# A change to a kernel

A Trainium2 kernel in raw Bass. Each change is traced through the code before it is run; then its result is given, and at the end why.

## The inputs

From the reference program:

~~~python
D_MODEL = 1024
BATCH = 1
SEQ = 256
DEPTH = 2
PLE_DIM = 256
NORM_EPS = 1e-6
MASK_VALUE = -1e30
SWA_Q_HEADS = 8
SWA_KV_HEADS = 2
SWA_HEAD_DIM = 64
SWA_WINDOW = 128
ROT_DIM = SWA_HEAD_DIM // 4
ROPE_THETA = 500000.0
GLA_HEADS = 4
GLA_DK = 64
GLA_DV = 128
GLA_GATE_RANK = 16
GLA_GATE_NORM = 16.0
GLA_CHUNK = 64
GDN_HEADS = 4
GDN_DK = 128
GDN_DV = 128
GDN_CONV = 4
GDN_CHUNK = 64
N_BRANCH = 3
N_GROUPS = 4
EXPERTS_PER_GROUP = 8
N_EXPERTS = N_GROUPS * EXPERTS_PER_GROUP
EXPERT_FF = 512
TOP_K = 2
MOE_BLOCK = 128
SWA_Q = SWA_Q_HEADS * SWA_HEAD_DIM
SWA_KV = SWA_KV_HEADS * SWA_HEAD_DIM
GLA_K = GLA_HEADS * GLA_DK
GLA_V = GLA_HEADS * GLA_DV
GDN_K = GDN_HEADS * GDN_DK
GDN_V = GDN_HEADS * GDN_DV
GDN_QKV = 2 * GDN_K + GDN_V
IN_SPLITS = (SWA_Q, SWA_KV, SWA_KV,
             GLA_K, GLA_K, GLA_V, GLA_GATE_RANK, GLA_V,
             GDN_QKV, GDN_HEADS, GDN_HEADS, GDN_V,
             N_BRANCH * D_MODEL)
IN_DIM = sum(IN_SPLITS)
~~~

The reference program's inputs, by name, type and shape:

~~~text
x: float32 [1, 256, 1024]
p: float32 [2, 1, 256, 256]
positions: int32 [1, 256]
attn_norm: float32 [2, 1024]
w_in: float32 [2, 1024, 7448]
q_norm: float32 [2, 64]
k_norm: float32 [2, 64]
sinks: float32 [2, 8]
gla_wa2: float32 [2, 16, 256]
gla_ba: float32 [2, 256]
gla_norm: float32 [2, 128]
gdn_conv: float32 [2, 4, 1536]
gdn_a_log: float32 [2, 4]
gdn_dt_bias: float32 [2, 4]
gdn_norm: float32 [2, 128]
w_br_a: float32 [2, 512, 1024]
w_br_b: float32 [2, 512, 1024]
w_br_c: float32 [2, 512, 1024]
w_o: float32 [2, 1024, 1024]
ffn_norm: float32 [2, 1024]
w_coarse: float32 [2, 1024, 4]
b_coarse: float32 [2, 4]
w_fine: float32 [2, 1024, 32]
b_fine: float32 [2, 32]
w_gate_e: float32 [2, 32, 1024, 512]
w_up_e: float32 [2, 32, 1024, 512]
w_down_e: float32 [2, 32, 512, 1024]
ple_norm: float32 [2, 1024]
w_ple_gate: float32 [2, 1024, 1024]
w_ple: float32 [2, 256, 1024]
~~~

## The kernel

This version passes the check below. Parts that the changes do not touch are left out, as marked.

~~~python
from contextlib import ExitStack
import numpy as np
import concourse.bass as bass
from concourse import mybir
F32 = mybir.dt.float32
I32 = mybir.dt.int32
ALU = mybir.AluOpType
ACT = mybir.ActivationFunctionType
AX = mybir.AxisListType
P = 128
D = 1024
SEQ = 256
T = SEQ // P
KT = D // P
EPS = 1e-6
BIG = 1e30
HEADS_A, KV_A, HD_A = 8, 2, 64
QK_A = (HEADS_A + KV_A) * HD_A
ROT = HD_A // 4
HALF = ROT // 2
H = 4
DK_B = 64
CHUNK = 64
RANK = 16
E = 32
GROUPS = 4
PER_GROUP = E // GROUPS
FF = 512
FT = FF // P
CAP = 32
TILES = P // CAP
FIRST_PASS = E // TILES
OVERFLOW = 16
UNITS = E + OVERFLOW
ROUNDS_LIMIT = FIRST_PASS + OVERFLOW // TILES
PLE = 256
SLOT = 8 * 520
C_AQ, C_AK, C_BQ, C_BK, C_BV, C_LR, C_BR = 0, 512, 768, 1024, 1280, 1792, 1808
C_CQKV, C_BETA, C_CG, C_GATE = 2320, 3856, 3864, 4376
STATIC = [
# ... lines 41 to 50 left out
 J_GA0, J_WA, J_GA1, J_WO0, J_WO1, J_ROUTER, J_PG0, J_PG1, J_PLE) = range(24)
BEFORE_MOE = J_ROUTER + 1
NS = len(STATIC)
# ... lines 54 to 56 left out
LEVELS = 6
FIRST_TABLES = ("ident", "eps", "eps4", "one")
# ... lines 59 to 82 left out
    at, off, parts = {}, 0, []
    for name, a in sorted(t.items(), key=lambda item: item[0] not in FIRST_TABLES):
        at[name] = (off, a.shape[1])
# ... lines 86 to 88 left out
TABLE_AT, TABLES = _tables()
FIRST_N = sum(TABLE_AT[name][1] for name in FIRST_TABLES)
INV_FREQ = np.float32(1.0) / np.float32(500000.0) ** (np.arange(0, ROT, 2, dtype=np.float32) / np.float32(ROT))
ROWS = {"qk_gain": QK_A, "gla_norm": 128, "gdn_norm": 128, "sinks": HEADS_A, "dt_bias": H, "a_log": H,
# ... lines 93 to 97 left out
ROW_N = _o
COLS = {"attn_norm": KT, "ffn_norm": KT, "ple_norm": KT, "conv": 48}
# ... lines 100 to 103 left out
COL_N = _o
class Signal:
    def __init__(self, sem, per):
        self.sem, self.per = sem, per
    def at(self, layer, k):
        return layer * self.per + k
def build(nc, a):
    with ExitStack() as ctx:
        _build(nc, a, ctx)
def _build(nc, a, ctx):
    L_N = a["x_layers"]
    def sb(name, shape, dt=F32):
        return ctx.enter_context(nc.sbuf_tensor(name, shape, dt))
    def signal(name, per=1):
        return Signal(ctx.enter_context(nc.semaphore(name)), per)
# ... lines 119 to 126 left out
    hT = sb("hT", [P, KT, SEQ])
# ... lines 128 to 130 left out
    work = sb("work", [P, 3 * SLOT + 16384])
    ps = ctx.enter_context(nc.psum_tensor("ps", [P, 8, 512], F32))
    class Arena:
        def __init__(self, ap):
            self.ap, self.off, self.size = ap, 0, ap.shape[1]
        def take(self, *dims, at=None):
            n = int(np.prod(dims))
            off = self.off if at is None else at
            if at is None:
                self.off += n
            assert off + n <= self.size, (off + n, self.size)
            v = self.ap[:, off:off + n]
            if len(dims) == 2:
                return v.rearrange("p (a b) -> p a b", a=dims[0])
            if len(dims) == 3:
                return v.rearrange("p (a b c) -> p a b c", a=dims[0], b=dims[1])
            return v
    A = Arena(work[:, 3 * SLOT:])
    scratch = Arena(work[:, 0:3 * SLOT])
    def table(name):
        o, n = TABLE_AT[name]
        return tab[:, o:o + n]
    def row(name):
        o, n = ROW_AT[name]
        return rows[:, o:o + n]
    def col(name):
        o, n = COL_AT[name]
        return cols[:, o:o + n]
    ident = table("ident")
    causal, after = table("causal"), table("after")
    ct = A.take(T, 1536)
    kT_c = A.take(4, SEQ)
    kbT_c = A.take(4, SEQ)
    qT_c = A.take(4, SEQ)
    qdT_c = A.take(4, SEQ)
    cg = A.take(T, 512)
    br = A.take(T, 512)
    bt = A.take(T, 1024)
    aq = A.take(T, 768)
    yT = A.take(4, SEQ)
    tmpA = A.take(T, 512)
    tmpk = scratch.take(T, 512)
    kg = scratch.take(T, 512)
    kd = scratch.take(T, 512)
    decT = scratch.take(T, 4, P)
    AT = scratch.take(T, 4, P)
    lower = scratch.take(T, 4, P)
    X = scratch.take(T, 4, P)
    XT = scratch.take(T, 4, P)
    Pm = scratch.take(T, 4, P)
    attG = scratch.take(T, 4, P)
# ... lines 182 to 189 left out
    def in_h(i):
        return h_flat[:, 512 * i:512 * (i + 1)].rearrange("p (t n) -> p t n", t=T)
    eb, enb, ea = in_h(0), in_h(1), in_h(2)
    qe, ke, kdb = eb, enb, ea
    Sb = scratch.take(3, 2, 256, at=4 * 1024)
    dum = scratch.take(2, 256, at=4 * 1024 + 1536)
    qeT = scratch.take(2, SEQ, at=6 * 1024)
    keT = scratch.take(2, SEQ, at=6 * 1024 + 512)
    attB = scratch.take(T, 4, P, at=8 * 1024)
    y_of = [scratch.take(T, 512, at=at) for at in (0, 7 * 1024, 0)]
    sq_of = [scratch.take(T, 512, at=at) for at in (1024, 2 * 1024)]
    merged = scratch.take(T, D, at=9 * 1024)
    kswap = scratch.take(T, P, at=11 * 1024)
    kTa = scratch.take(SEQ, at=11 * 1024 + 256)
    kTb = scratch.take(SEQ, at=11 * 1024 + 512)
    scores = A.take(HEADS_A, 3 * P, at=0)
    pT = A.take(24, P, at=3072)
    qT_a = qdT_c
    QUAD = TILES * 1024
    def in_slot(c):
        return work[:, c * QUAD:(c + 1) * QUAD].rearrange("p (j k n) -> p j k n", j=TILES, k=2)
    def down_slot(k):
        at = work[:, 4 * QUAD:5 * QUAD] if k == 0 else ring[:, k - 1, 0:QUAD]
        return at.rearrange("p (j n) -> p j n", j=TILES)
    M = Arena(work[:, 5 * QUAD:])
    sel = M.take(T, TILES, CAP)
    selw = M.take(T, TILES, CAP)
    selwT = M.take(SEQ)
    xgT = M.take(KT, P)
    sig = M.take(FF)
    act_h = M.take(FF)
    hgT = M.take(FT, P)
    ye = M.take(D)
    lg = M.take(T, 36)
    oh_g = M.take(T, GROUPS)
    msk_g = M.take(T, GROUPS)
    fm = M.take(T, E)
    tmpe = M.take(T, E)
# ... lines 228 to 234 left out
    more = M.take(E, SEQ // CAP - 1)
    over_n = M.take(E)
    cum_a = M.take(E)
    cum_b = M.take(E)
    over_total = M.take(1)
    over_rounds = M.take(1)
    quarter = M.take(4)
    unit_off = M.take(OVERFLOW)
    row_f = M.take(64)
    pin = M.take(T, PLE)
    pinT = act_h.rearrange("p (k n) -> p k n", k=2)
    gtmp = xgT.rearrange("p k n -> p (k n)").rearrange("p (t n) -> p t n", t=T)
    hT_flat = hT.rearrange("p k n -> p (k n)")
    unit_of = hT_flat[:, 0:OVERFLOW * E].rearrange("p (v e) -> p v e", v=OVERFLOW)
    unit_lo = hT_flat[:, OVERFLOW * E:2 * OVERFLOW * E].rearrange("p (v e) -> p v e", v=OVERFLOW)
    unit_x = hT_flat[:, 2 * OVERFLOW * E:4 * OVERFLOW * E].rearrange("p (t v e) -> p t v e", t=T, v=OVERFLOW)
    tbl = sb("tbl", [1, L_N * 64], I32)
    base_f = sb("base_f", [P, 1])
    so = [0]
    def sm(*dims):
        n = int(np.prod(dims))
        v = small[:, so[0]:so[0] + n]
        so[0] += n
        assert so[0] <= 512
        if len(dims) == 2:
            return v.rearrange("p (a b) -> p a b", a=dims[0])
        if len(dims) == 3:
            return v.rearrange("p (a b c) -> p a b c", a=dims[0], b=dims[1])
        return v
# ... lines 264 to 304 left out
    s_static_used = signal("static_chunk_used", NS)
# ... lines 306 to 355 left out
    s_gt_p = signal("merge_products", 9)
    s_gt_e = signal("merge_gate_tanhs", 12)
    s_mg = signal("merge_added", 12)
# ... lines 359 to 373 left out
    s_tra_p = signal("swa_transposed")
    s_tra = signal("swa_transposed_taken")
    s_sc_p = signal("scores_products", T)
    s_sc = signal("scores_masked", T)
    s_sx = signal("scores_centered")
    s_pe = signal("probs_ready")
    s_pt_p = signal("probs_transposed", 6)
    s_pt = signal("probs_taken", 6)
    s_pv = signal("pv_products", T)
    s_mT_p = signal("merged_transposed", 4)
    s_mT = signal("merged_taken", 4)
    s_wo = signal("wo_products", 2)
    s_x = signal("x_updated", 2 * T)
    s_rt = signal("router_exp_args", 2)
    s_rte = signal("router_exps", 2)
    s_ch = signal("chosen_ready")
    s_pos_p = signal("positions_summed")
    s_tbl = signal("rounds_planned")
    s_units = signal("overflow_units_planned")
    s_init = signal("moe_zeroed")
# ... lines 394 to 416 left out
    BEFORE, ROUNDS_AT, LAST = UNITS, UNITS + 1, UNITS + 2
    def plan(eng, L, at, lo, hi):
        return eng.value_load(tbl[0:1, bass.ds(L * 64 + at, 1)], min_val=lo, max_val=hi)
    block = ctx.enter_context(nc.Block())
    def slot_view(j):
        name, c0, n = STATIC[j]
        kt = {"w_br_a": 4, "w_br_b": 4, "w_br_c": 4, "w_ple": 2}.get(name, KT)
        return ring[:, j % 3, 0:kt * n].rearrange("p (k n) -> p k n", k=kt)
    def chunk_used(L, j):
        return L * NS + 3 + j + 1
    def slot_loaded(L, j):
        return 16 * (L * (NS // 3) + j // 3 + 1)
    @block.sync
    def _(sp):
        sp.dma_start(posi[:, :], a["positions"].rearrange("(t p) -> p t", p=P),
                     allow_slow_non_contiguous=True).then_inc(s_posi.sem, 16)
        sp.dma_start(x[:, :, :], a["x"].rearrange("(t p) d -> p t d", p=P)).then_inc(s_x0.sem, 16)
        sp.dma_start(tab[:, 0:FIRST_N], a["tables"][:, 0:FIRST_N]).then_inc(s_tab0.sem, 16)
        w_gate = a["w_gate_e"].rearrange("l e (p k) n -> (l e) p (k n)", k=KT)
        w_up = a["w_up_e"].rearrange("l e (p k) n -> (l e) p (k n)", k=KT)
        w_down = a["w_down_e"].rearrange("l e (p k) n -> (l e) p (k n)", k=FT)
        def one(ap, i):
            return ap[bass.ds(i, 1)]
        with sp.Fori(0, L_N) as L:
            sp.wait_ge(s_par_used.sem, s_par_used.at(L, 1))
            sp.dma_start(cols[:, :], one(a["cols"], L).rearrange("l p n -> (l p) n")).then_inc(s_par.sem, 16)
            sp.dma_start(rows[:, :], one(a["rows"], L).rearrange("l n -> (l n)").partition_broadcast(P)
                         ).then_inc(s_par.sem, 16)
            sp.dma_start(wa2[:, :], one(a["wa2"], L).rearrange("l k n -> (l k) n")).then_inc(s_par.sem, 16)
            def load_static(j):
                name, c0, n = STATIC[j]
                kt = slot_view(j).shape[1]
                src = one(a[name], L)[:, :, c0:c0 + n].rearrange("l (p k) n -> (l p) k n", k=kt)
                sp.dma_start(slot_view(j), src).then_inc(s_slot[j % 3].sem, 16)
            for j in range(BEFORE_MOE):
                if j != J_AQ:
                    sp.wait_ge(s_static_used.sem, chunk_used(L, j - 2 if j == J_BK else j - 3))
                load_static(j)
            def load_quarters(matrix, experts, c, place, signal_):
                for j in range(TILES):
                    src = one(matrix, experts[j])[:, :, c * 1024:(c + 1) * 1024].rearrange("l p n -> (l p) n")
                    sp.dma_start(place[:, j], src).then_inc(signal_.sem, 16)
            def in_place(c):
                return in_slot(c).rearrange("p j k n -> p j (k n)")
            def load_in(matrix, experts, c):
                load_quarters(matrix, experts, c, in_place(c), s_in[c])
            def load_down(experts, k):
                load_quarters(w_down, experts, k, down_slot(k), s_dn[k])
            first = [L * E + j for j in range(TILES)]
            sp.wait_ge(s_mT.sem, s_mT.at(L, 4))
            for c in range(4):
                load_in(w_gate, first, c)
            load_down(first, 0)
            for c in range(3):
                sp.wait_ge(s_static_used.sem, chunk_used(L, BEFORE_MOE + c - 3))
                load_down(first, c + 1)
            sp.wait_ge(s_tbl.sem, L + 1)
            base = plan(sp, L, BEFORE, 0, 4096)
            n_rounds = plan(sp, L, ROUNDS_AT, FIRST_PASS, ROUNDS_LIMIT)
            for c in range(4):
                sp.wait_ge(s_in_used.sem, 8 * base + (c + 1))
                if c == 3:
                    sp.wait_ge(s_units.sem, L + 1)
                load_in(w_up, first, c)
            with sp.Fori(0, n_rounds - 1) as g:
                prev = base + g
                experts = [L * E + plan(sp, L, 4 * g + (4 + j), 0, E - 1) for j in range(TILES)]
                for c in range(4):
                    sp.wait_ge(s_in_used.sem, 8 * prev + (c + 5))
                    load_in(w_gate, experts, c)
                for c in range(4):
                    sp.wait_ge(s_in_used.sem, 8 * prev + (c + 9))
                    load_in(w_up, experts, c)
                for k in range(FT):
                    sp.wait_ge(s_dn_used.sem, 4 * prev + (k + 1))
                    load_down(experts, k)
            last = plan(sp, L, LAST, FIRST_PASS - 1, 4096)
            for j in (J_PG0, J_PLE, J_PG1):
                sp.wait_ge(s_dn_used.sem, 4 * last + (j - J_PG0 + 2))
                load_static(j)
        for t in range(T):
            sp.wait_ge(s_pg.sem, 4 * L_N + 2 * t + 2)
            sp.dma_start(a["out"].rearrange("(t p) d -> p t d", p=P)[:, t, :], x[:, t, :]).then_inc(s_out.sem, 16)
        sp.wait_ge(s_out.sem, 16 * T)
    @block.gpsimd
    def _(pool):
# ... lines 503 to 506 left out
        with pool.Fori(0, L_N) as L:
            for l in range(LEVELS):
                for t in range(T):
# ... lines 510 to 515 left out
                    pool.tensor_tensor(lower[:, t], AT[:, t],
                                       table(f"level{l}").unsqueeze(1).broadcast_to([P, 4, P]),
                                       ALU.mult).then_inc(s_lv.sem, 1)
            pool.wait_ge(s_wo.sem, s_wo.at(L, 1))
            pool.dma_start(pin, a["p"][bass.ds(L, 1)].rearrange("l (t p) n -> p (l t) n", p=P)
                           ).then_inc(s_pin.sem, 16)
# ... lines 522 to 524 left out
    def _(pe):
        mm = nc.tensor.matmul
        tr = nc.tensor.transpose
# ... lines 528 to 532 left out
        with pe.Fori(0, L_N) as L:
            def h_block(t, k):
                return h[:, t, k * P:(k + 1) * P]
            def x_block(t, k):
                return x[:, t, k:D:KT]
            def transpose_tile(n, block, t):
                for q in range(2):
                    for k in range(4):
                        last = tr(ps[:, 4 + 2 * t + q, k * P:(k + 1) * P], block(t, 4 * q + k), ident)
                    last.then_inc(s_hTp.sem, 1)
            def token_major(j, t, bank, c0, n, at=0):
                w = slot_view(j)
                for k in range(w.shape[1]):
                    last = mm(ps[:, bank, at:at + n], hT[:, k, t * P:(t + 1) * P], w[:, k, c0:c0 + n],
                              start=(k == 0), stop=(k == w.shape[1] - 1))
                return last
            def need(j):
                pe.wait_ge(s_slot[j % 3].sem, slot_loaded(L, j))
# ... lines 551 to 554 left out
            def channel_group(g):
                need(J_CQ + g)
                w = slot_view(J_CQ + g)
                if g == 2:
                    pe.wait_ge(s_conv_y.sem, s_conv_y.at(L, 1))
                for m in range(4):
                    b = (0 if g % 2 == 0 else 6) + m // 2
                    for k in range(KT):
                        last = mm(ps[:, b, (m % 2) * SEQ:(m % 2 + 1) * SEQ], w[:, k, m * P:(m + 1) * P],
                                  hT[:, k, :], start=(k == 0), stop=(k == KT - 1))
                last.then_inc(s_static_used.sem, 1)
            def conv_transposes(g):
                pe.wait_ge(s_conv_s.sem, s_conv_s.at(L, g + 1))
                if g:
                    pe.wait_ge(s_ct.sem, s_ct.at(L, g))
                for t in range(T):
                    for m in range(4):
                        last = tr(ps[:, 2 + t, m * P:(m + 1) * P], conv_y[:, m, t * P:(t + 1) * P], ident)
                last.then_inc(s_ct_p.sem, 1)
# ... lines 574 to 612 left out
            def c_transposes(i, src, b, ready):
                ready()
                for t in range(T):
                    for hh in range(H):
                        last = tr(ps[:, b + t, hh * P:(hh + 1) * P], src[:, t, hh * P:(hh + 1) * P], ident)
                last.then_inc(s_trc_p.sem, 1)
            def k_ready():
                pe.wait_ge(s_kqn.sem, L + 1)
                pe.wait_ge(s_pj_act.sem, s_pj_act.at(L, 1))
                pe.wait_ge(s_G.sem, s_G.at(L, 2))
            c_transposes(0, ct[:, :, 512:1024], 6, k_ready)
            def kb_ready():
                pe.wait_ge(s_kb.sem, L + 1)
                pe.wait_ge(s_pj_dve.sem, s_pj_dve.at(L, 2))
# ... lines 627 to 630 left out
            def q_ready():
                pe.wait_ge(s_trc.sem, s_trc.at(L, 1))
# ... lines 633 to 647 left out
            def qd_ready():
                pe.wait_ge(s_qd.sem, L + 1)
            c_transposes(3, ct[:, :, 0:512], 6, qd_ready)
            units = [(J_BK, 0), (J_BK, 1), (J_AQ, 0), (J_AQ, 1)]
            def unit(i):
                j, t = units[i]
                if t == 0:
                    need(j)
                    pe.wait_ge(s_pj_act.sem, s_pj_act.at(L, 2 + i // 2))
                last = token_major(j, t, t, 0, 512)
                if t == 1:
                    last.then_inc(s_static_used.sem, 1)
# ... lines 660 to 730 left out
            def gla_state_product(n):
                t, r = n // 2, CHUNK * (n % 2)
                b = 1 - n % 2
                if n == 2:
                    pe.wait_ge(s_Sb.sem, s_Sb.at(L, 1))
                for g in range(2):
                    last = mm(ps[:, b, g * 256:(g + 1) * 256], kdb[r:r + CHUNK, t, g * P:(g + 1) * P],
                              bt[r:r + CHUNK, t, 512 + g * 256:512 + (g + 1) * 256], start=True, stop=True)
                last.then_inc(s_du_p.sem, 1)
# ... lines 740 to 763 left out
            def gla_products():
                pe.wait_ge(s_trb.sem, L + 1)
                for odd in range(2):
                    for t in range(T):
                        for g in range(2):
                            r = DK_B * odd
                            last = mm(ps[:, 4 + odd, (2 * t + g) * P:(2 * t + g + 1) * P],
                                      keT[r:r + DK_B, g, t * P:(t + 1) * P], qeT[r:r + DK_B, g, t * P:(t + 1) * P],
                                      start=True, stop=True)
                    last.then_inc(s_ab_p.sem, 1)
                gla_state_product(2)
# ... lines 775 to 788 left out
                            last = mm(out[:, g * 256:(g + 1) * 256], qeT[:, g, t * P + r:t * P + r + CHUNK],
                                      Sb[:, n - 1, g, :], start=False, stop=(g == 1), skip_group_check=True)
                last.then_inc(s_oc.sem, 1)
            def y_transposes(n):
                pe.wait_ge(s_y.sem, s_y.at(L, n + 1))
                for t in range(T):
                    for k in range(4):
                        last = tr(ps[:, 6 + t, k * P:(k + 1) * P], y_of[n][:, t, k:512:4], ident)
                last.then_inc(s_yT_p.sem, 1)
            def merge_gate(n, jg, t):
                if t == 0:
                    need(jg)
                if n:
                    pe.wait_ge(s_mg.sem, s_mg.at(L, 4 * n + t - 1))
                last = token_major(jg, t, t, 0, 512)
                if t == T - 1:
                    last.then_inc(s_static_used.sem, 1)
            def branch_product(t, f, jg):
                w = slot_view(jg + 1)
                for k in range(4):
                    last = mm(ps[:, 2 + t, :], yT[:, k, t * P:(t + 1) * P], w[:, k, f * 512:(f + 1) * 512],
                              start=(k == 0), stop=(k == 3))
                return last
            def merge_first(n, jg):
                need(jg + 1)
                pe.wait_ge(s_yT.sem, s_yT.at(L, n + 1))
                for t in range(T):
                    branch_product(t, 0, jg).then_inc(s_gt_p.sem, 1)
            def merge_second(n, jg):
                need(jg + 2)
                pe.wait_ge(s_mg.sem, s_mg.at(L, 4 * n + 1))
                token_major(jg + 2, 0, 0, 0, 512)
                branch_product(0, 1, jg).then_inc(s_gt_p.sem, 1)
                pe.wait_ge(s_mg.sem, s_mg.at(L, 4 * n + 2))
                branch_product(1, 1, jg).then_inc(s_static_used.sem, 1)
                token_major(jg + 2, 1, 1, 0, 512).then_inc(s_static_used.sem, 1)
            merge_gate(0, J_GC0, 0)
            merge_gate(0, J_GC0, 1)
            y_transposes(0)
            merge_first(0, J_GC0)
            merge_second(0, J_GC0)
            pe.wait_ge(s_ak.sem, L + 1)
            for t in range(T):
                for g in range(4):
                    tr(ps[:, 4 + t, g * P:(g + 1) * P], aq[:, t, g * P:(g + 1) * P], ident)
# ... lines 834 to 838 left out
            def score(hh, t, out):
                r = HD_A * (hh % 2)
                kv = hh // (HEADS_A // KV_A)
                keys = (kTa if kv == hh % 2 else kTb)[r:r + HD_A, 0:P * (t + 1)]
                return mm(out, qT_a[r:r + HD_A, hh // 2, t * P:(t + 1) * P], keys, start=True, stop=True)
# ... lines 844 to 867 left out
                    out = ps[:, 4 + 2 * t + hh // 4, (hh % 4) * P:(hh % 4 + 1) * P]
                    for kb in range(t + 1):
                        last = mm(out, pT[:, 3 * hh + (kb + 1 if t else 0), :], aq[:, kb, 640:768],
                                  start=(kb == 0), stop=(kb == t))
                last.then_inc(s_pv.sem, 1)
            y_transposes(2)
            merge_gate(2, J_GA0, 1)
            merge_first(2, J_GA0)
            merge_second(2, J_GA0)
            for t in range(T):
                pe.wait_ge(s_mg.sem, s_mg.at(L, 11 + t))
                for q in range(2):
                    for k in range(4):
                        last = tr(ps[:, 4 + 2 * t + q, k * P:(k + 1) * P], merged[:, t, 4 * q + k:D:KT], ident)
                    last.then_inc(s_mT_p.sem, 1)
            need(J_WO0)
            need(J_WO1)
            for t in range(T):
                pe.wait_ge(s_mT.sem, s_mT.at(L, 2 * t + 2))
                for f in range(2):
                    token_major(J_WO0 + f, t, 2 * f + t, 0, 512).then_inc((s_wo, s_static_used)[t].sem, 1)
                    if t == 1 and f == 0:
                        pe.wait_ge(s_x.sem, s_x.at(L, 1))
                        transpose_tile(1, x_block, 0)
            need(J_ROUTER)
            pe.wait_ge(s_hT.sem, s_hT.at(L, 6))
            token_major(J_ROUTER, 0, 4, 0, 36)
            pe.wait_ge(s_x.sem, s_x.at(L, 2))
            transpose_tile(1, x_block, 1)
            pe.wait_ge(s_hT.sem, s_hT.at(L, 8))
            token_major(J_ROUTER, 1, 5, 0, 36).then_inc(s_static_used.sem, 1)
            pe.wait_ge(s_init.sem, L + 1)
            for t in range(T):
# ... lines 901 to 909 left out
            def gather():
                for k in range(KT):
                    for t in range(T):
                        last = mm(ps[:, 4 + k // 4, (k % 4) * P:(k % 4 + 1) * P], h_block(t, k),
                                  sel[:, t].rearrange("p j s -> p (j s)"), start=(t == 0), stop=(t == T - 1))
                return last
            def scatter_tile(t):
                for f in range(2):
                    last = mm(ps[:, 2 * t + f, :], selwT[:, t * P:(t + 1) * P], ye[:, f * 512:(f + 1) * 512],
                              start=False, stop=False, skip_group_check=True)
                return last
            def expert_in(bank, fill):
                for c in range(4):
                    pe.wait_ge(s_in[c].sem, 64 * fill)
                    for k in range(2):
                        for j in range(TILES):
                            last = mm(ps[CAP * j:CAP * (j + 1), bank, :], xgT[:, 2 * c + k, CAP * j:CAP * (j + 1)],
                                      in_slot(c)[:, j, k, :], start=(c + k == 0), stop=(c == 3 and k == 1))
                    last.then_inc(s_in_used.sem, 1)
# ... lines 929 to 969 left out
            for t in range(T):
                scatter_tile(t).then_inc(s_acc.sem, 1)
            pe.wait_ge(s_x.sem, s_x.at(L, T + 1))
            transpose_tile(2, x_block, 0)
            w = slot_view(J_PLE)
# ... lines 975 to 997 left out
    def _(act):
        def fn(*args, **kw):
            return nc.scalar.activation(*args, **kw)
        eps, one = table("eps"), table("one")
        def table_of(function):
            fn(warm[:, 0:1], one, function)
# ... lines 1004 to 1010 left out
        with act.Fori(0, L_N) as L:
            def rms_of_x(n):
                for t in range(T):
                    if n == 0:
                        act.wait_ge(s_pg.sem, 4 * L + 2 * t + 2)
                    else:
                        act.wait_ge(s_x.sem, s_x.at(L, (n - 1) * T + t + 1))
                    fn(h[:, t, :], x[:, t, :], ACT.Square, accum_out=ss[:, t:t + 1])
                    act.drain()
                    if n < 2:
                        fn(rms[:, t:t + 1], ss[:, t:t + 1], ACT.Sqrt, scale=1.0 / D, bias=eps).then_inc(s_ss.sem, 1)
                    else:
                        fn(rms[:, t:t + 1], ss[:, t:t + 1], ACT.Sqrt, scale=4.0 / D, bias=table("eps4")
                           ).then_inc(s_ss.sem, 1)
# ... lines 1025 to 1057 left out
            def take_c(i, dst, b):
                act.wait_ge(s_trc_p.sem, s_trc_p.at(L, i + 1))
                for t in range(T):
                    last = fn(dst[:, :, t * P:(t + 1) * P], ps[:, b + t, :].rearrange("p (h n) -> p h n", h=H),
                              ACT.Copy)
                last.then_inc(s_trc.sem, 1)
# ... lines 1064 to 1073 left out
            fn(aq[:, :, 512:768], ps[:, 0:2, 0:256], ACT.Copy)
            fn(bt[:, :, 0:256], ps[:, 0:2, 256:512], ACT.Copy).then_inc(s_pj_act.sem, 1)
            take_c(3, qdT_c, 6)
            for l in range(1, LEVELS):
                for t in range(T):
                    act.wait_ge(s_P_p.sem, s_P_p.at(L, 2 * l + t + 1))
                    if l > 1:
                        act.wait_ge(s_D_p.sem, s_D_p.at(L, 2 * (l - 2) + t + 1))
                    fn(Pm[:, t], ps[:, 2 + t, :].rearrange("p (h n) -> p h n", h=H), ACT.Copy).then_inc(s_P.sem, 1)
                if l in (1, 3):
                    act.wait_ge(s_static_used.sem, chunk_used(L, J_BK + l // 2))
                    if l == 1:
                        last = fn(bt[:, :, 256:768], ps[:, 0:2, :], ACT.Copy)
# ... lines 1087 to 1091 left out
            act.drain()
            fn(zab, zab, ACT.Ln, bias=one).then_inc(s_la.sem, 1)
            for t in range(T):
                act.wait_ge(s_wu_p.sem, s_wu_p.at(L, t + 1))
                act.wait_ge(s_trc.sem, s_trc.at(L, 4))
                fn(wT[:, :, t * P:(t + 1) * P], ps[:, 2 + t, :].rearrange("p (h n) -> p h n", h=H), ACT.Copy)
                if t == 0:
                    act.wait_ge(s_vn.sem, s_vn.at(L, 1))
                fn(u[:, t, :], ps[:, 4 + t, :], ACT.Copy).then_inc(s_wu.sem, 1)
            act.wait_ge(s_b_p.sem, L + 1)
            fn(eb.rearrange("p t n -> p (t n)"), ps[:, 0, :], ACT.Exp)
# ... lines 1103 to 1106 left out
            fn(qeT.rearrange("p g n -> p (g n)"), ps[:, 4, :], ACT.Copy)
            fn(keT.rearrange("p g n -> p (g n)"), ps[:, 5, :], ACT.Copy).then_inc(s_trb.sem, 1)
            def take_yT(n):
                act.wait_ge(s_yT_p.sem, s_yT_p.at(L, n + 1))
                for t in range(T):
                    last = fn(yT[:, :, t * P:(t + 1) * P], ps[:, 6 + t, :].rearrange("p (k n) -> p k n", k=4), ACT.Copy)
                last.then_inc(s_yT.sem, 1)
            def o_norm(n):
                for t in range(T):
                    act.wait_ge(s_oc.sem, s_oc.at(L, 2 * n + t + 1))
                    for hh in range(H):
                        fn(sq_of[n][:, t, hh * P:(hh + 1) * P], ps[:, 2 + 2 * n + t, hh * P:(hh + 1) * P], ACT.Square,
                           accum_out=sso[:, n, t, hh:hh + 1])
                act.drain()
                fn(rmso[:, n], sso[:, n], ACT.Sqrt, scale=4.0 / P, bias=table("eps4")).then_inc(s_onr.sem, 1)
            table_of(ACT.Sqrt)
            o_norm(0)
            o_norm(1)
            take_yT(0)
            act.wait_ge(s_asq.sem, L + 1)
            fn(ssa, ssa, ACT.Sqrt, scale=1.0 / HD_A, bias=eps).then_inc(s_ar.sem, 1)
            def gate(i):
                if i % 4 < 3:
                    act.wait_ge(s_gt_p.sem, s_gt_p.at(L, 3 * (i // 4) + i % 4 + 1))
                else:
                    act.wait_ge(s_static_used.sem, chunk_used(L, J_GC1 + 3 * (i // 4)))
                if i >= 2:
                    act.wait_ge(s_mg.sem, s_mg.at(L, i - 1))
                fn(tmpA[:, i % 2, :], ps[:, i % 2, :], ACT.Tanh, scale=0.5).then_inc(s_gt_e.sem, 1)
            table_of(ACT.Tanh)
            for i in range(4):
# ... lines 1138 to 1141 left out
            fn(kTa, ps[:, 6, 0:256], ACT.Copy)
            fn(kTb, ps[:, 6, 256:512], ACT.Copy).then_inc(s_tra.sem, 1)
            take_yT(1)
            gate(4)
# ... lines 1146 to 1150 left out
            gate(7)
            for i in range(6):
                act.wait_ge(s_pt_p.sem, s_pt_p.at(L, i + 1))
                fn(pT[:, 4 * i:4 * i + 4, :], ps[:, 4 + i % 4, :].rearrange("p (k n) -> p k n", k=4), ACT.Copy
                   ).then_inc(s_pt.sem, 1)
            take_yT(2)
            for i in range(8, 12):
                gate(i)
            table_of(ACT.Sqrt)
            for q in range(4):
                act.wait_ge(s_mT_p.sem, s_mT_p.at(L, q + 1))
                t, half = divmod(q, 2)
                fn(hT[:, 4 * half:4 * half + 4, t * P:(t + 1) * P],
                   ps[:, 4 + q, :].rearrange("p (k n) -> p k n", k=4), ACT.Copy, scale=0.5).then_inc(s_mT.sem, 1)
            rms_of_x(1)
            for i in range(2):
                act.wait_ge(s_rt.sem, s_rt.at(L, i + 1))
                if i == 0:
                    last = fn(lg[:, :, 0:GROUPS], lg[:, :, 0:GROUPS], ACT.Exp)
                else:
                    last = fn(e2, e2, ACT.Exp)
                last.then_inc(s_rte.sem, 1)
            act.wait_ge(s_tbl.sem, L + 1)
# ... lines 1174 to 1177 left out
            with act.Fori(0, n_rounds) as g:
                gg = base + g
                act.wait_ge(s_in_used.sem, 8 * gg + 4)
                fn(sig, ps[:, 6, :], ACT.Tanh, scale=0.5).then_inc(s_sig.sem, 1)
                act.wait_ge(s_scat.sem, gg + 1)
                act.wait_ge(s_swT_p.sem, gg + 2)
                fn(selwT, ps[:, 6, 0:256], ACT.Copy).then_inc(s_swT.sem, 1)
                act.wait_ge(s_hg_p.sem, gg + 1)
                fn(hgT.rearrange("p k n -> p (k n)"), ps[:, 7, :], ACT.Copy).then_inc(s_hg.sem, 1)
                act.wait_ge(s_dn_used.sem, 4 * gg + 4)
                fn(ye.rearrange("p (f n) -> p f n", f=2), ps[:, 4:6, :], ACT.Copy).then_inc(s_ye.sem, 1)
            table_of(ACT.Sqrt)
            act.wait_ge(s_pl_p.sem, L + 1)
            fn(pinT.rearrange("p k n -> p (k n)"), ps[:, 6, :], ACT.Copy).then_inc(s_pl.sem, 1)
            rms_of_x(2)
            table_of(ACT.Tanh)
            act.wait_ge(s_rs.sem, L + 1)
            for i in range(4):
                if i < 3:
                    act.wait_ge(s_pg_p.sem, s_pg_p.at(L, i + 1))
                else:
                    act.wait_ge(s_static_used.sem, chunk_used(L, J_PLE))
                fn(gtmp[:, i % 2, :], ps[:, 2 * (i % 2), :], ACT.Tanh, scale=rstd[:, i // 2:i // 2 + 1]
                   ).then_inc(s_pg_e.sem, 1)
    @block.vector
    def _(dve):
        v = nc.vector
        tt, ts, stt = v.tensor_tensor, v.tensor_scalar, v.scalar_tensor_tensor
        def over(ap, shape):
            return ap.broadcast_to(shape)
# ... lines 1208 to 1245 left out
        with dve.Fori(0, L_N) as L:
            def reciprocal_rms(n):
                dve.wait_ge(s_ss.sem, s_ss.at(L, n * T + T))
                return v.reciprocal(rstd, rms)
            def normed(n, t):
                dve.wait_ge(s_ss.sem, s_ss.at(L, n * T + t + 1))
                v.reciprocal(rstd[:, t:t + 1], rms[:, t:t + 1])
                dve.drain()
                return ts(h[:, t, :].rearrange("p (k d) -> p k d", k=KT), x[:, t, :].rearrange("p (d k) -> p k d", k=KT),
                          rstd[:, t:t + 1], None, ALU.mult)
            def take_hT(n, gain, t):
                for q in (2 * t, 2 * t + 1):
                    half = q % 2
                    dve.wait_ge(s_hTp.sem, s_hTp.at(L, 4 * n + q + 1))
                    tt(hT[:, 4 * half:4 * half + 4, t * P:(t + 1) * P],
                       ps[:, 4 + q, :].rearrange("p (k n) -> p k n", k=4),
                       over(col(gain)[:, 4 * half:4 * half + 4].unsqueeze(2), [P, 4, P]), ALU.mult
                       ).then_inc(s_hT.sem, 1)
            def twice_gated(out, half_tanh, gated):
                return stt(out=out, in0=half_tanh, scalar=1.0, in1=gated, op0=ALU.add, op1=ALU.mult)
# ... lines 1266 to 1308 left out
            def heads(ap):
                return ap.rearrange("p t (h n) -> p t h n", n=P)
# ... lines 1311 to 1324 left out
            def by_head(out, in0, scale, **kw):
                return tt(heads(out), heads(in0), over(scale.unsqueeze(3), [P, T, H, P]), ALU.mult)
# ... lines 1327 to 1354 left out
            def heads_of(bank):
                return ps[:, bank, :].rearrange("p (h n) -> p h n", h=H)
            def gla_log_a():
                dve.wait_ge(s_z.sem, s_z.at(L, 1))
                v.tensor_copy(la.rearrange("p t n -> p (t n)"), ps[:, 0, :])
                dve.drain()
                stt(out=zab, in0=la, scalar=-1.0, in1=la, op0=ALU.mult, op1=ALU.max).then_inc(s_z.sem, 1)
# ... lines 1362 to 1377 left out
            def scan_v(n):
                t, r = n // 2, CHUNK * (n % 2)
                rs = slice(r, r + CHUNK)
                if n == 0:
                    dve.wait_ge(s_wu_p.sem, s_wu_p.at(L, 1))
                    v.tensor_copy(vnew[rs, t, :], ps[rs, 4, :]).then_inc(s_vn.sem, 1)
                else:
                    dve.wait_ge(s_ws.sem, s_ws.at(L, n))
                    tt(vnew[rs, t, :], u[rs, t, :], ps[rs, 6, :], ALU.subtract).then_inc(s_vn.sem, 1)
            def scan_S(n):
                t = n // 2
                dve.wait_ge(s_ds.sem, s_ds.at(L, n + 1))
                new = ps[:, 7, :].rearrange("p (h n) -> p h n", h=H)
                if n == 0:
                    v.tensor_copy(Sc, new).then_inc(s_S.sem, 1)
                else:
                    tt(Sc, Sc, over(expG[:, t, 2 + n % 2, :].unsqueeze(2), [P, H, P]), ALU.mult)
                    dve.drain()
                    tt(Sc, Sc, new, ALU.add).then_inc(s_S.sem, 1)
                dve.drain()
# ... lines 1398 to 1413 left out
            dve.wait_ge(s_la.sem, s_la.at(L, 1))
            stt(out=la, in0=la, scalar=0.0, in1=zab, op0=ALU.min, op1=ALU.subtract).then_inc(s_la.sem, 1)
            dve.wait_ge(s_la.sem, s_la.at(L, 2))
            ts(la, la, 1.0 / 16.0, None, ALU.mult).then_inc(s_lar.sem, 1)
# ... lines 1418 to 1422 left out
            tt(ke, bt[:, :, 256:512], enb, ALU.mult)
            tt(kdb, bt[:, :, 256:512], ea, ALU.mult).then_inc(s_qke.sem, 1)
            gla_state(0)
            scan_v(2)
# ... lines 1427 to 1434 left out
            gla_state(2)
            def head_norm(n, bank, gate, gain):
                y = y_of[n]
                tt(heads(gate), heads(gate), over(row(gain).unsqueeze(1).unsqueeze(1), [P, T, H, P]), ALU.mult)
                dve.wait_ge(s_onr.sem, s_onr.at(L, n + 1))
                v.reciprocal(rmso[:, n], rmso[:, n])
                dve.drain()
                by_head(y, ps[:, bank:bank + 2, :], rmso[:, n])
                dve.drain()
                tt(y, y, gate, ALU.mult).then_inc(s_y.sem, 1)
            def merge(i):
                f, t = (i % 4) // 2, i % 2
                e = tmpA[:, t, :]
                dve.wait_ge(s_gt_e.sem, s_gt_e.at(L, i + 1))
                dst = merged[:, t, f * 512:(f + 1) * 512]
                if i < 4:
                    twice_gated(dst, e, ps[:, 2 + t, :]).then_inc(s_mg.sem, 1)
                else:
                    twice_gated(e, e, ps[:, 2 + t, :])
                    dve.drain()
                    tt(dst, dst, e, ALU.add).then_inc(s_mg.sem, 1)
            head_norm(0, 2, cg, "gdn_norm")
            head_norm(1, 4, br, "gla_norm")
            qk = aq[:, :, 0:QK_A].rearrange("p t (h n) -> p t h n", n=HD_A)
# ... lines 1459 to 1526 left out
            for i in range(8, 12):
                merge(i)
            dve.drain()
            for t in range(T):
                for f in range(2):
                    if t == 0:
                        dve.wait_ge(s_wo.sem, s_wo.at(L, f + 1))
                    else:
                        dve.wait_ge(s_static_used.sem, chunk_used(L, J_WO0 + f))
                    last = tt(x[:, t, f * 512:(f + 1) * 512], x[:, t, f * 512:(f + 1) * 512], ps[:, 2 * f + t, :],
                              ALU.add)
                last.then_inc(s_x.sem, 1)
                take_hT(1, "ffn_norm", t)
                normed(1, t)
            dve.wait_ge(s_static_used.sem, chunk_used(L, J_ROUTER))
            for t in range(T):
                stt(out=lg[:, t, :], in0=ps[:, 4 + t, 0:36], scalar=rstd[:, t:t + 1], in1=row("b_router"),
                    op0=ALU.mult, op1=ALU.add)
            dve.drain()
            gl = lg[:, :, 0:GROUPS]
            v.tensor_reduce(gmx, gl, AX.X, ALU.max)
            dve.drain()
            def first_max(dst, vals, top, desc):
                for t in range(T):
                    stt(out=dst[:, t, :], in0=vals[:, t, :], scalar=top[:, t:t + 1], in1=desc, op0=ALU.is_equal,
                        op1=ALU.mult)
                dve.drain()
                v.tensor_reduce(pk, dst, AX.X, ALU.max)
                dve.drain()
                tt(dst, dst, over(pk.unsqueeze(2), [P, T, E]), ALU.is_equal)
                dve.drain()
# ... lines 1558 to 1587 left out
            dve.drain()
            def select(dst, g):
                for t in range(T):
                    last = tt(dst[:, t], over(uq[:, t, bass.ds(4 * g, TILES)].unsqueeze(2), [P, TILES, CAP]),
                              over(table("place").unsqueeze(1), [P, TILES, CAP]), ALU.is_equal)
                return last
# ... lines 1594 to 1615 left out
            def take_gathered():
                for half in range(2):
                    last = tt(xgT[:, 4 * half:4 * half + 4, :], ps[:, 4 + half, :].rearrange("p (k n) -> p k n", k=4),
                              over(col("ffn_norm")[:, 4 * half:4 * half + 4].unsqueeze(2), [P, 4, P]), ALU.mult)
                last.then_inc(s_xg.sem, 1)
# ... lines 1621 to 1649 left out
            def of_units(values):
                tt(unit_x, over(unit_of.unsqueeze(1), [P, T, OVERFLOW, E]),
                   over(values.unsqueeze(2), [P, T, OVERFLOW, E]), ALU.mult)
                dve.drain()
                v.tensor_reduce(values_of_units, unit_x, AX.X, ALU.add)
                dve.drain()
# ... lines 1656 to 1711 left out
def kernel(**inputs):
# ... lines 1713 to 1715 left out
    L = i["w_in"].shape[0]
    def by_feature(g):
        return g.reshape(L, P, -1)
    conv = i["gdn_conv"].transpose(0, 2, 1).reshape(L, 12, P, 4).transpose(0, 2, 1, 3).reshape(L, P, 48)
    arrays = {
# ... lines 1721 to 1726 left out
        "rows": np.concatenate([np.tile(i["q_norm"], (1, HEADS_A)), np.tile(i["k_norm"], (1, KV_A)), i["gla_norm"],
# ... lines 1728 to 1738 left out
    for name, v in arrays.items():
        v = np.ascontiguousarray(v)
        feed[f"in_{name}"] = v
        a[name] = nc.dram_tensor(f"in_{name}", v.shape, mybir.dt.from_np(v.dtype), kind="ExternalInput").ap()
    a["out"] = nc.dram_tensor("out_x", (SEQ, D), F32, kind="ExternalOutput").ap()
# ... lines 1744 to 1747 left out
~~~

## The check

Each version is built for the chip and then run in the instruction-level simulator with its race detector on. The run must end, and the outputs must be finite and agree with the reference within bounds. A version can fail by a data race, a semaphore race, a deadlock, NaN or inf, wrong values, a read of memory that it has not written, or a refusal by the build. The simulator fills memory that was never written with NaN and refuses most reads of bytes that still belong to an earlier tile.

## Change 1, to the kernel above

~~~diff
--- before.py
+++ after.py
@@ -165,10 +165,10 @@
     qdT_c = A.take(4, SEQ)
     cg = A.take(T, 512)
     br = A.take(T, 512)
-    bt = A.take(T, 1024)
     aq = A.take(T, 768)
     yT = A.take(4, SEQ)
     tmpA = A.take(T, 512)
+    bt = A.take(T, 1024)
     tmpk = scratch.take(T, 512)
     kg = scratch.take(T, 512)
     kd = scratch.take(T, 512)
@@ -198,7 +198,7 @@
     attB = scratch.take(T, 4, P, at=8 * 1024)
     y_of = [scratch.take(T, 512, at=at) for at in (0, 7 * 1024, 0)]
     sq_of = [scratch.take(T, 512, at=at) for at in (1024, 2 * 1024)]
-    merged = scratch.take(T, D, at=9 * 1024)
+    mergedT = bt.rearrange("p t n -> p (t n)").rearrange("p (k n) -> p k n", k=KT)
     kswap = scratch.take(T, P, at=11 * 1024)
     kTa = scratch.take(SEQ, at=11 * 1024 + 256)
     kTb = scratch.take(SEQ, at=11 * 1024 + 512)
@@ -215,6 +215,7 @@
     sel = M.take(T, TILES, CAP)
     selw = M.take(T, TILES, CAP)
     selwT = M.take(SEQ)
+    pin = M.take(T, PLE)
     xgT = M.take(KT, P)
     sig = M.take(FF)
     act_h = M.take(FF)
@@ -241,7 +242,6 @@
     quarter = M.take(4)
     unit_off = M.take(OVERFLOW)
     row_f = M.take(64)
-    pin = M.take(T, PLE)
     pinT = act_h.rearrange("p (k n) -> p k n", k=2)
     gtmp = xgT.rearrange("p k n -> p (k n)").rearrange("p (t n) -> p t n", t=T)
     hT_flat = hT.rearrange("p k n -> p (k n)")
@@ -380,8 +380,6 @@
     s_pt_p = signal("probs_transposed", 6)
     s_pt = signal("probs_taken", 6)
     s_pv = signal("pv_products", T)
-    s_mT_p = signal("merged_transposed", 4)
-    s_mT = signal("merged_taken", 4)
     s_wo = signal("wo_products", 2)
     s_x = signal("x_updated", 2 * T)
     s_rt = signal("router_exp_args", 2)
@@ -446,7 +444,11 @@
             def load_static(j):
                 name, c0, n = STATIC[j]
                 kt = slot_view(j).shape[1]
-                src = one(a[name], L)[:, :, c0:c0 + n].rearrange("l (p k) n -> (l p) k n", k=kt)
+                src = one(a[name], L)[:, :, c0:c0 + n]
+                if name == "w_o":
+                    src = src.rearrange("l (k p) n -> p (l k) n", p=P)
+                else:
+                    src = src.rearrange("l (p k) n -> (l p) k n", k=kt)
                 sp.dma_start(slot_view(j), src).then_inc(s_slot[j % 3].sem, 16)
             for j in range(BEFORE_MOE):
                 if j != J_AQ:
@@ -463,7 +465,7 @@
             def load_down(experts, k):
                 load_quarters(w_down, experts, k, down_slot(k), s_dn[k])
             first = [L * E + j for j in range(TILES)]
-            sp.wait_ge(s_mT.sem, s_mT.at(L, 4))
+            sp.wait_ge(s_mg.sem, s_mg.at(L, 12))
             for c in range(4):
                 load_in(w_gate, first, c)
             load_down(first, 0)
@@ -795,33 +797,43 @@
                     for k in range(4):
                         last = tr(ps[:, 6 + t, k * P:(k + 1) * P], y_of[n][:, t, k:512:4], ident)
                 last.then_inc(s_yT_p.sem, 1)
-            def merge_gate(n, jg, t):
-                if t == 0:
+            def gate_product(j, i):
+                w = slot_view(j)
+                for b in range(2):
+                    c0 = (2 * i + b) * P
+                    for k in range(KT):
+                        last = mm(ps[:, i, b * SEQ:(b + 1) * SEQ], w[:, k, c0:c0 + P], hT[:, k, :],
+                                  start=(k == 0), stop=(k == KT - 1))
+                return last
+            def merge_gate(n, jg, i):
+                if i == 0:
                     need(jg)
                 if n:
-                    pe.wait_ge(s_mg.sem, s_mg.at(L, 4 * n + t - 1))
-                last = token_major(jg, t, t, 0, 512)
-                if t == T - 1:
+                    pe.wait_ge(s_mg.sem, s_mg.at(L, 4 * n + i - 1))
+                last = gate_product(jg, i)
+                if i == 1:
                     last.then_inc(s_static_used.sem, 1)
-            def branch_product(t, f, jg):
+            def branch_product(i, half, jg):
                 w = slot_view(jg + 1)
-                for k in range(4):
-                    last = mm(ps[:, 2 + t, :], yT[:, k, t * P:(t + 1) * P], w[:, k, f * 512:(f + 1) * 512],
-                              start=(k == 0), stop=(k == 3))
+                for b in range(2):
+                    c0 = (4 * half + 2 * i + b) * P
+                    for k in range(4):
+                        last = mm(ps[:, 2 + i, b * SEQ:(b + 1) * SEQ], w[:, k, c0:c0 + P], yT[:, k, :],
+                                  start=(k == 0), stop=(k == 3))
                 return last
             def merge_first(n, jg):
                 need(jg + 1)
                 pe.wait_ge(s_yT.sem, s_yT.at(L, n + 1))
-                for t in range(T):
-                    branch_product(t, 0, jg).then_inc(s_gt_p.sem, 1)
+                for i in range(2):
+                    branch_product(i, 0, jg).then_inc(s_gt_p.sem, 1)
             def merge_second(n, jg):
                 need(jg + 2)
                 pe.wait_ge(s_mg.sem, s_mg.at(L, 4 * n + 1))
-                token_major(jg + 2, 0, 0, 0, 512)
+                gate_product(jg + 2, 0)
                 branch_product(0, 1, jg).then_inc(s_gt_p.sem, 1)
                 pe.wait_ge(s_mg.sem, s_mg.at(L, 4 * n + 2))
                 branch_product(1, 1, jg).then_inc(s_static_used.sem, 1)
-                token_major(jg + 2, 1, 1, 0, 512).then_inc(s_static_used.sem, 1)
+                gate_product(jg + 2, 1).then_inc(s_static_used.sem, 1)
             merge_gate(0, J_GC0, 0)
             merge_gate(0, J_GC0, 1)
             y_transposes(0)
@@ -874,21 +886,24 @@
             merge_gate(2, J_GA0, 1)
             merge_first(2, J_GA0)
             merge_second(2, J_GA0)
-            for t in range(T):
-                pe.wait_ge(s_mg.sem, s_mg.at(L, 11 + t))
-                for q in range(2):
-                    for k in range(4):
-                        last = tr(ps[:, 4 + 2 * t + q, k * P:(k + 1) * P], merged[:, t, 4 * q + k:D:KT], ident)
-                    last.then_inc(s_mT_p.sem, 1)
             need(J_WO0)
             need(J_WO1)
-            for t in range(T):
-                pe.wait_ge(s_mT.sem, s_mT.at(L, 2 * t + 2))
+            def wo_product(t, f, bank, ks):
+                w = slot_view(J_WO0 + f)
+                for k in ks:
+                    last = mm(ps[:, bank, :], mergedT[:, k, t * P:(t + 1) * P], w[:, k, :],
+                              start=(k == 0), stop=(k == KT - 1))
+                return last
+            for ready, ks in ((10, range(4)), (11, range(4, 6)), (12, range(6, KT))):
+                pe.wait_ge(s_mg.sem, s_mg.at(L, ready))
                 for f in range(2):
-                    token_major(J_WO0 + f, t, 2 * f + t, 0, 512).then_inc((s_wo, s_static_used)[t].sem, 1)
-                    if t == 1 and f == 0:
-                        pe.wait_ge(s_x.sem, s_x.at(L, 1))
-                        transpose_tile(1, x_block, 0)
+                    last = wo_product(0, f, 4 + f, ks)
+                    if ready == 12:
+                        last.then_inc(s_wo.sem, 1)
+            wo_product(1, 0, 1, range(KT)).then_inc(s_static_used.sem, 1)
+            pe.wait_ge(s_x.sem, s_x.at(L, 1))
+            transpose_tile(1, x_block, 0)
+            wo_product(1, 1, 3, range(KT)).then_inc(s_static_used.sem, 1)
             need(J_ROUTER)
             pe.wait_ge(s_hT.sem, s_hT.at(L, 6))
             token_major(J_ROUTER, 0, 4, 0, 36)
@@ -1157,11 +1172,6 @@
             for i in range(8, 12):
                 gate(i)
             table_of(ACT.Sqrt)
-            for q in range(4):
-                act.wait_ge(s_mT_p.sem, s_mT_p.at(L, q + 1))
-                t, half = divmod(q, 2)
-                fn(hT[:, 4 * half:4 * half + 4, t * P:(t + 1) * P],
-                   ps[:, 4 + q, :].rearrange("p (k n) -> p k n", k=4), ACT.Copy, scale=0.5).then_inc(s_mT.sem, 1)
             rms_of_x(1)
             for i in range(2):
                 act.wait_ge(s_rt.sem, s_rt.at(L, i + 1))
@@ -1443,10 +1453,10 @@
                 dve.drain()
                 tt(y, y, gate, ALU.mult).then_inc(s_y.sem, 1)
             def merge(i):
-                f, t = (i % 4) // 2, i % 2
+                t = i % 2
                 e = tmpA[:, t, :]
                 dve.wait_ge(s_gt_e.sem, s_gt_e.at(L, i + 1))
-                dst = merged[:, t, f * 512:(f + 1) * 512]
+                dst = mergedT[:, 2 * (i % 4):2 * (i % 4) + 2, :].rearrange("p k n -> p (k n)")
                 if i < 4:
                     twice_gated(dst, e, ps[:, 2 + t, :]).then_inc(s_mg.sem, 1)
                 else:
@@ -1533,8 +1543,8 @@
                         dve.wait_ge(s_wo.sem, s_wo.at(L, f + 1))
                     else:
                         dve.wait_ge(s_static_used.sem, chunk_used(L, J_WO0 + f))
-                    last = tt(x[:, t, f * 512:(f + 1) * 512], x[:, t, f * 512:(f + 1) * 512], ps[:, 2 * f + t, :],
-                              ALU.add)
+                    xs = x[:, t, f * 512:(f + 1) * 512]
+                    last = stt(out=xs, in0=ps[:, (4 + f, 1 + 2 * f)[t], :], scalar=0.5, in1=xs, op0=ALU.mult, op1=ALU.add)
                 last.then_inc(s_x.sem, 1)
                 take_hT(1, "ffn_norm", t)
                 normed(1, t)
~~~

### Trace

1. The diff, in order.
 - `bt` is taken after `tmpA`, so `aq`, `yT` and `tmpA` move down.
 - `merged` (scratch) goes; `mergedT` is a [P, 8, 256] view of `bt`.
 - `pin` moves forward in `M`.
 - `s_mT_p` and `s_mT` go.
 - `w_o` loads as `(k p)`.
 - SP's first MoE wait becomes `s_mg` 12.
 - Gate and branch products are feature-major, in banks 0..3.
 - The merged transposes go; wo uses banks 4, 5 for t=0 and 1, 3 for t=1.
 - ACT loses four copies.
 - `merge` writes `mergedT`.
 - The x update becomes `stt` with 0.5.

2. Offsets in floats. In `A`: `cg` 7168..8192, `br` 8192..9216, `aq` 9216..10752, `yT` ..11776, `tmpA` ..12800, `bt` 12800..14848. `A` begins at work 12480, so `bt` is work 25280..27328. `M` begins at 20480, so `bt` covers M 4800..6848. In `M`: `pin` 768..1280, `xgT` 1280..2304, `sig` ..2816, `act_h` ..3328, `hgT` ..3840, `ye` ..4864, `lg` 4864..4936. Both totals are unchanged, so the arena assertion is unaffected.

3. Does a layout disagree with the products? `gate_product(j, i)` puts feature block 2i+b at `ps[:, i, b * SEQ:...]`, with features on partitions and tokens on columns. For i=0 these are blocks 0, 1; for i=1, 2, 3. The second chunk `jg + 2` carries merge indices 2 and 3, blocks 4..7. `branch_product(i, half, jg)` takes `(4 * half + 2 * i + b) * P`: half 1, i=1 gives blocks 6, 7. `dst = mergedT[:, 2 * (i % 4):...]` gives 0,1 / 2,3 / 4,5 / 6,7. They agree. The contraction layouts, hT with `(p k)` and yT with `k:512:4`, are unchanged.

4. Two start/stop groups share each bank. By the Trainium skill, `first_mm` clears bits over the bank but not data. Group b=0 has finished before b=1 starts, so its values stay. Each output is 256 columns inside one bank, and lhsT is 128 by 128: legal.

5. Does wo contract matching rows? `mergedT[:, k]` holds feature 128k+p on partition p. The new load `"l (k p) n -> p (l k) n"` puts row 128k+p there. The old load paired row 8p+k with `merged[:, t, 4*q+k:D:KT]`, so rows were in natural order. The form of the rearrange matches the `pin` load with `bass.ds(L, 1)`; n is still a 512-float run. The STATIC names are left out; the branch rests on the chunk being called "w_o".

6. Is the 0.5 lost? ACT's `scale=0.5` is gone; `stt` computes `ps * 0.5 + xs`. One PSUM input and one SBUF input is legal on VectorE, and x in place has equal element positions. The factor is applied once, since `twice_gated` is still unscaled.

7. May merge(0) overwrite `bt` while GLA still reads it? PE reads v in `gla_state_product` and the output products. `head_norm(1...)` precedes every merge on DVE, waiting `s_onr` 2; ACT's `o_norm(1)` waits `s_oc` 3 and 4, set by the GLA outputs. The matmuls complete in program order, as the Trainium skill states for TensorE, so the earlier state products are finished too. DVE's own reads for `ke` and `kdb` are earlier in its queue, with the `dve.drain()` calls of `head_norm` between them and merge(0). Lines 1459..1526 and 182..189 are left out; a SWA scratch under the name `bt` cannot be excluded there, but no printed line shows one.

8. Merge loop, n=2. PE waits `s_mg` 7 and 8 for banks 0 and 1. Branch products fill 2 and 3 (`s_gt_p` 7, 8). Gates 8 and 9 read banks 0, 1; merges 8, 9 bring `s_mg` to 9, 10. `merge_second` waits 9, refills banks 0 and 2 (`s_gt_p` 9); waits 10, refills 3 and 1 with two `s_static_used` increments. Gate 10 waits `s_gt_p` 9; gate 11 waits `chunk_used(J_GA1)`. `tmpA` reuse waits `s_mg` i-1. The n=0 and n=1 trips have the same counts less 8 and 4.

9. wo pieces. At count 10, merges 8 and 9 are done: blocks 0..3, `range(4)`. At 11: 4, 5. At 12: 6, 7. Two groups stay open in banks 4 and 5, each with its own start at k=0, and no other write to those banks intervenes. Last readers of 4 and 5: pT copies and the PV output, consumed before `s_y` 3, which PE waited for in `y_transposes(2)`.

10. t=1 writes bank 1 with no new wait, and bank 3 after the `s_x` 1 wait. Gate 11 read bank 1 before merge 11, and merge 11 read bank 3 before `s_mg` 12, already waited. DVE reads bank 4 after `s_wo` 1 and bank 5 after `s_wo` 2; PE meanwhile writes 5, then 1. `transpose_tile(1, x_block, 0)` overwrites 4 and 5 only after `s_x` 1, incremented after both reads. For t=1 DVE reads `1 + 2*f`, banks 1 and 3, on WO0 and WO1's counts. Router t=0 reuses bank 4 after `s_hT` 6.

11. Removed waits. `s_mT` guarded hT and the old merged scratch. hT is now last read by gate products; DVE rewrites it in `take_hT(1, ...)` after a PE signal that follows those. SP's `s_mg` 12 releases work 0..20480, A up to 8000: scores, pT, `cg`, qdT. All of those reads precede merge 11 by the chain PE gate → ACT gate(11) → DVE. `mergedT`, `yT` and `tmpA` lie above 20480.

12. Is a cycle possible? WO0's load waits GA0 use, WO1's WA use, the router's GA1 use; all three increments come before `need(J_WO0)` in PE order. SP waits on `s_mg` only after these loads are issued. `s_static_used` increments keep the order WA, GA1, WO0, WO1, router. ACT's rms_of_x(1) waits on `s_x`, which needs no later ACT work. No cycle.

13. Does an M write hit live `mergedT`? `pin`, sent after `s_wo` 1, covers A 8768..9280: tail of `br` and 64 floats of `aq`. Head_norm(1) and the SWA transposes are finished by then. `lg` and `ye` overlap `mergedT`, but `lg` is first written after `chunk_used(L, J_ROUTER)`, past both wo tiles. ACT's exps come later still. The positions of the left-out tiles (228..234) do not matter to printed writers, since DVE's lines from merge 11 to the router wait are printed and write only x, hT, h and rstd.

14. Next layer: ACT writes `bt` and `aq` over M tiles, including `gtmp`. The first norm waits `s_pg` 4L+2t+2, after the previous layer's final DVE work, and PE's `pin` reads precede `s_pl_p`. This is ordered.

15. Forecast: a pass. The riskiest new access is merge(0) writing over `bt`; the line that closes it is `act.wait_ge(s_oc.sem, s_oc.at(L, 2 * n + t + 1))` through `s_onr`. The remaining doubt is an unseen alias of `bt` or a different name for the w_o chunk.

Verdict before the run: it passes the check (chance of passing: 84 in 100).

### Result

The version passed the check. It also gave the right result on a Trainium2 chip.

## Why change 1 passed

A near version failed with a data race:

~~~text
RaceCondition: Single-core race (core 0)
WRITE(work) without proper synchronization with prior op READ(work) which is PE instruction #973, but this WRITE is only synchronized with PE instructions through #968. The current op is SDMA packets on SWDGE queue 0 (qPoolDynamic) engines 0,1,2,3,4,5,6,7,8,9,10,11,12,13,14,15 (#1 on engine 0).
Prior Instruction I-2004 :  PE Matmult out=[dt.float32@ps_set+512:[[4096, 128], [1, 512]]] in=[dt.float32@ring_set+1024:[[12480, 128], [1, 512]], dt.float32@work_set+25920:[[28864, 128], [1, 128]]] start_tensor_calc=False stop_tensor_calc=False tile_size=(128, 128) tile_position=(0, 0) 
[cut]
~~~

From that version to this one:

~~~diff
--- before.py
+++ after.py
@@ -216,4 +216,5 @@
     selw = M.take(T, TILES, CAP)
     selwT = M.take(SEQ)
+    pin = M.take(T, PLE)
     xgT = M.take(KT, P)
     sig = M.take(FF)
@@ -242,5 +243,4 @@
     unit_off = M.take(OVERFLOW)
     row_f = M.take(64)
-    pin = M.take(T, PLE)
     pinT = act_h.rearrange("p (k n) -> p k n", k=2)
     gtmp = xgT.rearrange("p k n -> p (k n)").rearrange("p (t n) -> p t n", t=T)
~~~

The place that could most easily break is Pool's load of `pin`. It waits only for `s_wo.at(L, 1)`, while PE goes on reading `mergedT`, now in `bt`, for the second token tile.

That signal comes from the last piece of `wo_product(0, 0, ...)`. `wo_product(0, 1, ...)` and both `wo_product(1, ...)` calls still have reads to come. What keeps this right is `pin = M.take(T, PLE)` directly after `selwT`. `pin` then covers work 21248..21760, and `mergedT` covers 25280..27328. The bytes under the new `pin` belong to `br` and the first 64 floats of `aq`, finished with before `s_wo` rises.

The near version took `pin` after `row_f`. Its start is not fully printed, but the message shows it reaching `mergedT`. `work_set+25920` is 25280 + 2·256 + 128, so k=2, t=1, and `ps_set+512` is bank 1: `wo_product(1, 0, 1, ...)`. If #968 is the matmul that raises `s_wo` to 1, two matmuls for f=1 and k=0, 1 follow, making k=2 exactly #973. The DMA was ordered only through #968.

The deciding rule comes from the message and the code: a wait orders only the PE instructions up to the one that signalled.

The trace in hindsight. The forecast was right. Step 13 decided it: it placed `pin` over `br` and 64 floats of `aq`, clear of `mergedT`, and named the `s_wo` 1 wait. Step 15 named merge(0) over `bt` as the riskiest access instead; the near run points to `pin`.

Step 8 is false in "The n=0 and n=1 trips have the same counts less 8 and 4". That holds for `s_mg`; `s_gt_p` is less 6 and 3, and at n=0 `merge_gate` skips its `s_mg` wait under `if n:`.

Steps 7, 9 and 14 rested partly on left-out lines. The pass settles the doubts about an alias of `bt` and the "w_o" name for the inputs run.

To carry over. When a buffer moves into an arena whose bytes another name shares, find each early-sent DMA into that arena and check either that its destination misses the buffer, as here, or that its wait follows the last read of the buffer, not just the first product made from it.
